# A change to a kernel

A Trainium2 kernel in raw Bass. Each change is traced through the code before it is run; then its result is given, and at the end why.

## The inputs

From the reference program:

~~~python
D_MODEL = 1024
BATCH = 1
SEQ = 256
DEPTH = 2
CHUNK = 64
N_MIXERS = 2
CONV_WIDTH = 31
HGRN_EXPAND = 128
HGRN_HEADS = D_MODEL // HGRN_EXPAND
HEAD_K = HGRN_EXPAND
HEAD_V = D_MODEL // HGRN_HEADS
FFN_DIM = 2816
N_EXPERTS = 8
TOP_K = 2
EXPERT_DIM = 3584
N_EVEN = (DEPTH + 1) // 2
N_ODD = DEPTH // 2
EPS = 1e-6
kernel_name = "hybrid_conformer_hgrn2_moe_trunk"
_drawn_inputs = setup_inputs
def setup_inputs(seed: int = 0) -> dict:
    key = jax.random.key(seed)
    ks = jax.random.split(key, 24)
    d, f32 = D_MODEL, jnp.float32
    def nrm(k, shape, fan_in, scale=1.0):
        return jax.random.normal(k, shape, f32) * (scale * fan_in ** -0.5)
    def gain(k, shape):
        return 1.0 + 0.05 * jax.random.normal(k, shape, f32)
    def bias(k, shape):
        return 0.02 * jax.random.normal(k, shape, f32)
    return {
        "x": jax.random.normal(ks[0], (BATCH, SEQ, d), f32),
        "norm_g": gain(ks[1], (DEPTH, 4, d)),
        "conv_w_in": nrm(ks[2], (N_EVEN, d, 2 * d), d),
        "conv_b_in": bias(ks[3], (N_EVEN, 2 * d)),
        "conv_dw_w": nrm(ks[4], (N_EVEN, CONV_WIDTH, d), CONV_WIDTH),
        "conv_dw_b": bias(ks[5], (N_EVEN, d)),
        "conv_ln_g": gain(ks[6], (N_EVEN, d)),
        "conv_ln_b": bias(ks[7], (N_EVEN, d)),
        "conv_w_out": nrm(ks[8], (N_EVEN, d, d), d),
        "conv_b_out": bias(ks[9], (N_EVEN, d)),
        "hgrn_w_in": nrm(ks[10], (N_ODD, d, 4 * d), d),
        "hgrn_lower_bounds": 0.5 * jax.random.normal(ks[11], (DEPTH, d), f32),
        "hgrn_norm_g": gain(ks[12], (N_ODD, HEAD_V)),
        "hgrn_w_out": nrm(ks[13], (N_ODD, d, d), d),
        "ffn_w_gu": nrm(ks[14], (N_EVEN, d, 2 * FFN_DIM), d),
        "ffn_w_down": nrm(ks[15], (N_EVEN, FFN_DIM, d), FFN_DIM),
        "moe_router": nrm(ks[16], (N_ODD, d, N_EXPERTS), d),
        "moe_w_gu": nrm(ks[17], (N_ODD, N_EXPERTS, d, 2 * EXPERT_DIM), d),
        "moe_w_down": nrm(ks[18], (N_ODD, N_EXPERTS, EXPERT_DIM, d), EXPERT_DIM),
    }
def setup_inputs(seed=0):
    import zlib
    import numpy as np
    out = dict(_drawn_inputs(seed))
    spreads = {}
    factors = {}
    for name, (base, spread) in spreads.items():
        noise = np.random.default_rng([zlib.crc32(name.encode()), seed]).standard_normal(out[name].shape)
        drawn = base * np.exp(spread * noise) if base else spread * noise
        out[name] = __import__('jax').numpy.asarray(drawn.astype(out[name].dtype))
    for name, factor in factors.items():
        out[name] = (out[name] * factor).astype(out[name].dtype)
    return out
~~~

## The kernel

This version passes the check below. Parts that the changes do not touch are left out, as marked.

~~~python
from contextlib import ExitStack
import concourse.bass as bass
from concourse import mybir
F32 = mybir.dt.float32
F32R = mybir.dt.float32r
I32 = mybir.dt.int32
U32 = mybir.dt.uint32
ACT = mybir.ActivationFunctionType
ALU = mybir.AluOpType
AX = mybir.AxisListType
P = 128
EPS = 1e-6
BANK = 512
PIECE = 2048
SCATTER_BANKS = (3, 4, 7, 2)
RAW_RING = 6
SPLIT_RING = 3
def trunk(nc, x, norm_g, conv_w_in, conv_b_in, conv_dw_w, conv_dw_b, conv_ln_g, conv_ln_b,
          conv_w_out, conv_b_out, hgrn_w_in, hgrn_lower_bounds, hgrn_norm_g, hgrn_w_out,
          ffn_w_gu, ffn_w_down, moe_router, moe_w_gu, moe_w_down, out):
    _, S, D = x.shape
    TT = S // P
    KT = D // P
    W = conv_dw_w.shape[1]
    FFN = ffn_w_down.shape[1]
    E = moe_router.shape[2]
    ED = moe_w_down.shape[2]
    HEADS = D // P
    HB = HEADS * TT
    FFN_CHUNK = 256
    FFN_STEPS = FFN // FFN_CHUNK
    MOE_CHUNK = 512
    MOE_STEPS = ED // MOE_CHUNK
    JOBS = 2 * E
    LEVELS = [64, 32, 16, 8, 4, 2, 1]
    assert TT == 2 and KT == 8 and FFN % FFN_CHUNK == 0 and ED % MOE_CHUNK == 0 and FFN_STEPS % 2 == 1
    CONV_IN = 0
    CONV_OUT = CONV_IN + 2 * D * KT * P // (P * PIECE)
    FFN0 = CONV_OUT + D * D // (P * PIECE)
    HGRN_QF = FFN0 + 3 * FFN_STEPS
    HGRN_VG = HGRN_QF + 2 * D * D // (P * PIECE)
    HGRN_OUT = HGRN_VG + 2 * D * D // (P * PIECE)
    MOE = HGRN_OUT + D * D // (P * PIECE)
    EXPERT_PIECES = 6 * MOE_STEPS
    EXPERT_TURNS = EXPERT_PIECES // RAW_RING
    with ExitStack() as ctx:
        def sb(name, shape, dt=F32):
            return ctx.enter_context(nc.sbuf_tensor(name, shape, dt))
        def sem(name):
            return ctx.enter_context(nc.semaphore(name))
# ... lines 51 to 60 left out
        cols = sb("cols", [P, 376])
        ident = sb("ident", [P, P])
        ones = sb("ones", [P, P])
        before = sb("before", [P, P])
# ... lines 65 to 71 left out
        newton = sb("newton", [P, 2, HB])
        lb_t = sb("lb_t", [P, 6, KT])
        lb_c = sb("lb_c", [P, 2, KT])
        logits = sb("logits", [P, TT, E])
        top = sb("top", [P, TT, 8])
        top_i = sb("top_i", [P, TT, 8], U32)
        top_f = sb("top_f", [P, TT, 8])
        chosen = sb("chosen", [P, 2, TT, E])
        sel = sb("sel", [P, TT, E])
        weight = sb("weight", [P, 4, TT])
        place = sb("place", [P, TT, E])
        busiest = sb("busiest", [P, 2])
        router = sb("router", [P, KT, E])
        router_hi = sb("router_hi", [P, KT, E], F32R)
        router_lo = sb("router_lo", [P, KT, E], F32R)
        slot_of = sb("slot_of", [P, TT, JOBS])
        gate_of = sb("gate_of", [P, TT, JOBS])
        tick = sb("tick", [P, 1])
        jobs_n = sb("jobs_n", [P, 1], I32)
        class Cut:
            at = 0
            @classmethod
            def take(cls, n):
                cls.at += n
                assert cls.at <= 17408, cls.at
                return scratch[:, cls.at - n:cls.at]
        Cut.at = 0
        tok = Cut.take(TT * D).rearrange("p (t d) -> p t d", t=TT)
        junk = Cut.take(TT * D)
        Cut.at = 0
        conv_u = Cut.take(KT * (S + W - 1)).rearrange("p (k s) -> p k s", k=KT)
        conv_y = Cut.take(KT * S).rearrange("p (k s) -> p k s", k=KT)
# ... lines 104 to 128 left out
        ysb = Cut.take(D)
        pick = Cut.take(TT * P).rearrange("p (t s) -> p t s", t=TT)
        pick_t = Cut.take(TT * P)
        level_mask = sb("level_mask", [P, len(LEVELS), P], mybir.dt.uint8)
        prow = s_same[:, 0:3 * P].rearrange("p (a b) -> p a b", a=3)
        psum = ctx.enter_context(nc.psum_tensor("psum", [P, 8, BANK], F32))
        LBD = hgrn_lower_bounds.shape[0]
        NG = 0
        B_IN = NG + 8 * KT
        DW_B = B_IN + 2 * KT
        LN_G = DW_B + KT
        LN_B = LN_G + KT
        LB = LN_B + KT
        ROWS0 = LB + LBD * KT
        TAPS = P
        HALF_W = (W + 1) // 2
        def tap_col(w, k):
            a, b = divmod(w, HALF_W)
            return TAPS + a * (HALF_W * KT) + b * KT + k
# ... lines 148 to 150 left out
        piece_used = sem("piece_used")
# ... lines 152 to 214 left out
        pick_turned = sem("pick_turned")
        pick_t_ready = sem("pick_t_ready")
        xg_hi = sem("xg_hi")
        xg_lo = sem("xg_lo")
# ... lines 219 to 222 left out
        moe_ht_lo = sem("moe_ht_lo")
        y_ready = sem("y_ready")
        scattered = sem("scattered")
        acc_added = sem("acc_added")
        moe_done = sem("moe_done")
        out_stored = sem("out_stored")
        block = ctx.enter_context(nc.Block())
        def bank(i, n=1):
            return psum[:, i:i + n, :].rearrange("p b c -> p (b c)")
        @block.sync
        def _(sp):
            def load(p, parts, turns=0):
                if p >= RAW_RING:
                    sp.wait_ge(lo_ready, turns * RAW_RING + (p - RAW_RING + 1))
                for dst, src in parts:
                    sp.dma_start(dst, src).then_inc(raw_loaded[p % RAW_RING], 32 // len(parts))
            def by_channel(p, w, k0, c0, c1=None):
                r = w.rearrange("(k p) n -> p k n", p=P)[:, k0:k0 + 4, :]
                d = raw[:, p % RAW_RING, :].rearrange("p (k n) -> p k n", k=4)
                if c1 is None:
                    return [(d, r[:, :, bass.ds(c0, 512)])]
                return [(d[:, :, 0:256], r[:, :, bass.ds(c0, 256)]), (d[:, :, 256:512], r[:, :, bass.ds(c1, 256)])]
            def by_row(p, w, r0):
                d = raw[:, p % RAW_RING, :].rearrange("p (k n) -> p k n", k=2)
                return [(d, w[bass.ds(r0, 2 * P), :].rearrange("(k p) n -> p k n", p=P))]
# ... lines 248 to 316 left out
        def _(pool):
            nc.gpsimd.memset(ones[:], 1.0).then_inc(consts_ready, 1)
            nc.gpsimd.iota(slot_i[:], pattern=[[1, P]], base=0, channel_multiplier=0)
            nc.gpsimd.iota(slot_p[:], pattern=[[0, 1]], base=0, channel_multiplier=1).then_inc(consts_ready, 1)
            pool.wait_ge(consts_ready, 2)
            nc.gpsimd.affine_select(out=ident[:], in_=ones[:], compare_op=ALU.is_equal, fill=0.0, base=0,
                                    pattern=[[-1, P]], channel_multiplier=1).then_inc(consts_ready, 1)
            nc.gpsimd.affine_select(out=before[:], in_=ones[:], compare_op=ALU.is_gt, fill=0.0, base=0,
                                    pattern=[[1, P]], channel_multiplier=-1).then_inc(consts_ready, 1)
            def load_row(i, src, n):
                if n:
                    pool.wait_ge(row_used[i], n)
                pool.dma_start(row[:, i, 0:src.shape[-1]], src.partition_broadcast(P)).then_inc(row_loaded[i], 16)
            load_row(0, conv_b_out[0], 0)
            load_row(1, norm_g[0, 1], 0)
            pool.dma_start(router[:], moe_router[0].rearrange("(k p) e -> p k e", p=P)).then_inc(small_loaded, 16)
            load_row(0, hgrn_norm_g[0], 1)
            load_row(1, norm_g[0, 3], 1)
            load_row(1, norm_g[1, 1], 2)
            load_row(0, norm_g[1, 2], 2)
            load_row(1, norm_g[1, 3], 3)
        @block.tensor
        def _(pe):
            mm = nc.tensor.matmul
            def wait_hi(p, turns=0):
                pe.wait_ge(hi_ready, turns * RAW_RING + (p + 1))
            def wait_lo(p, turns=0):
                pe.wait_ge(lo_ready, turns * RAW_RING + (p + 1))
            def turn(n, src):
                pe.wait_ge(normed, n + 1)
                for k in range(KT):
                    for t in range(TT):
                        last = nc.tensor.transpose(psum[:, k // 2, (k % 2) * S + t * P:(k % 2) * S + (t + 1) * P],
                                                   src[:, t, k * P:(k + 1) * P], ident[:])
                    if k % 2:
                        last.then_inc(turned, 1)
                pe.wait_ge(turn_lo, 4 * (n + 1))
            def channel_out(p, kh, banks):
                for part, rhss in ((w_hi, (xt_hi, xt_lo)), (w_lo, (xt_hi,))):
                    (wait_hi if part is w_hi else wait_lo)(p)
                    wv = part[:, p % SPLIT_RING, :].rearrange("p (k n) -> p k n", k=4)
                    for kk in range(4):
                        for b in range(4):
                            for rhs in rhss:
                                first = kh == 0 and kk == 0 and b % 2 == 0 and part is w_hi and rhs is xt_hi
                                last = mm(psum[:, banks + b // 2, (b % 2) * S:(b % 2 + 1) * S],
                                          wv[:, kk, b * P:(b + 1) * P], rhs[:, 4 * kh + kk, :],
                                          start=first, stop=kh == 1 and kk == 3 and part is w_lo,
                                          skip_group_check=True)
                last.then_inc(piece_used, 1)
            def token_cols(p, kh, banks, tiles, turns=0):
                for part, lhss in ((w_hi, (xt_hi, xt_lo)), (w_lo, (xt_hi,))):
                    (wait_hi if part is w_hi else wait_lo)(p, turns)
                    wv = part[:, p % SPLIT_RING, :].rearrange("p (k n) -> p k n", k=4)
                    for kk in range(4):
                        for t in range(tiles):
                            for lhs in lhss:
                                last = mm(psum[:, banks[t], :], lhs[:, 4 * kh + kk, t * P:(t + 1) * P], wv[:, kk, :],
                                          start=kh == 0 and kk == 0 and part is w_hi and lhs is xt_hi,
                                          stop=kh == 1 and kk == 3 and part is w_lo)
                last.then_inc(piece_used, 1)
            def token_rows(p, operands, banks, tiles, first, final, turns=0):
                for part in (w_hi, w_lo):
                    (wait_hi if part is w_hi else wait_lo)(p, turns)
                    wv = part[:, p % SPLIT_RING, :].rearrange("p (k n) -> p k n", k=2)
                    for kk in range(2):
                        for t in range(tiles):
                            for i, lhs in enumerate(operands(kk, t)[:2 if part is w_hi else 1]):
                                for half in range(2):
                                    last = mm(psum[:, banks + 2 * t + half, :], lhs,
                                              wv[:, kk, half * BANK:(half + 1) * BANK],
                                              start=first and kk == 0 and part is w_hi and i == 0,
                                              stop=final and kk == 1 and part is w_lo)
                last.then_inc(piece_used, 1)
            def from_xt(k0):
                return lambda k, t: (xt_hi[:, k0 + k, t * P:(t + 1) * P], xt_lo[:, k0 + k, t * P:(t + 1) * P])
# ... lines 393 to 398 left out
            nc.tensor.transpose(psum[:, 4, P + HALF_W * KT:P + HALF_W * KT + n], prow[0:n, 2, :],
                                ident[0:n, 0:n]).then_inc(cols_turned, 1)
            turn(0, tok)
            for c in range(4):
# ... lines 403 to 407 left out
            for k in range(KT):
                last = mm(psum[:, 4, 0:S], ones[:], conv_y[:, k, :], start=k == 0, stop=k == KT - 1)
            last.then_inc(mean_sum, 1)
            pe.wait_ge(conv_squared, 1)
            for k in range(KT):
                last = mm(psum[:, 5, 0:S], ones[:], conv_sq[:, k, :], start=k == 0, stop=k == KT - 1)
            last.then_inc(var_sum, 1)
            pe.wait_ge(conv_lo, 1)
            for n in range(4):
                token_rows(CONV_OUT + n, from_xt(2 * n), 4, TT, n == 0, n == 3)
            turn(1, tok)
            def ffn_turn(c):
                pe.wait_ge(ffn_hid, c + 1)
                for k in range(2):
                    for t in range(TT):
                        last = nc.tensor.transpose(psum[:, 2, k * S + t * P:k * S + (t + 1) * P],
                                                   hid[:, t * 256 + k * P:t * 256 + (k + 1) * P], ident[:])
                last.then_inc(ffn_turned, 1)
            def ffn_hidden(k, t):
                return ht_hi[:, k * S + t * P:k * S + (t + 1) * P], ht_lo[:, k * S + t * P:k * S + (t + 1) * P]
            def ffn_step(j, c, i, opens=False):
                p = FFN0 + 2 + 3 * j
                pe.wait_ge(ffn_hid, c + 1)
                token_cols(p, 0, (0, 1), TT, i)
                ffn_turn(c)
                token_cols(p + 1, 1, (0, 1), TT, i)
                pe.wait_ge(ffn_ht_lo, c + 1)
                token_rows(p + 2, ffn_hidden, 4, TT, opens, False, i)
# ... lines 436 to 451 left out
            def scores(n):
                f = lev[n % 2]
                if n:
                    pe.wait_ge(level_factors, n)
                    pe.wait_ge(level_taken, n)
                cross = n == len(LEVELS) + 1
                for b in range(HEADS if cross else HB):
                    s, t = (2 * b, 2 * b + 1) if cross else (b, b)
                    keys, queries = (f, f) if n else (hk, hq)
                    last = mm(psum[:, 4 + b // 4, (b % 4) * P:(b % 4 + 1) * P], keys[:, s * P:(s + 1) * P],
                              queries[:, t * P:(t + 1) * P], start=True, stop=True)
                last.then_inc(level_scores, 1)
            pe.wait_ge(q_ready, 4)
            for n in range(8):
# ... lines 466 to 475 left out
            for t in range(TT):
                for hd in range(HEADS):
# ... lines 478 to 481 left out
                    last = mm(o, s_same[:, b:b + P], hv[:, t * D + hd * P:t * D + (hd + 1) * P],
                              start=t == 0, stop=True)
            last.then_inc(o_proj, 1)
            turn(3, ho)
            for n in range(4):
# ... lines 487 to 489 left out
            for t in range(TT):
                ops = ((xt_hi, router_hi), (xt_lo, router_hi), (xt_hi, router_lo))
                for i, (a, b) in enumerate(ops):
                    for k in range(KT):
                        last = mm(psum[:, 7, t * E:(t + 1) * E], a[:, k, t * P:(t + 1) * P], b[:, k, :],
                                  start=i == 0 and k == 0, stop=i == 2 and k == KT - 1)
            last.then_inc(logits_done, 1)
            pe.wait_ge(sel_ready, 1)
            mm(psum[:, 6, 0:E], before[:], sel[:, 0, :], start=True, stop=True)
            mm(psum[:, 6, E:2 * E], before[:], sel[:, 1, :], start=True, stop=False)
            mm(psum[:, 6, E:2 * E], ones[:], sel[:, 0, :], start=False, stop=True)
            mm(psum[:, 6, 2 * E:3 * E], ones[:], sel[:, 0, :], start=True, stop=False)
            mm(psum[:, 6, 2 * E:3 * E], ones[:], sel[:, 1, :], start=False, stop=True).then_inc(count_done, 1)
            pe.wait_ge(tables_ready, 1)
            jobs = pe.value_load(jobs_n[0:1, 0:1], min_val=E, max_val=JOBS)
            def moe_turn(n):
                pe.wait_ge(moe_hid, n + 2)
                for k in range(4):
                    last = nc.tensor.transpose(psum[:, 2, k * P:(k + 1) * P], hid[:, k * P:(k + 1) * P], ident[:])
                last.then_inc(moe_turned, 1)
            def slot_hidden(k0):
                return lambda k, t: (ht_hi[:, (k0 + k) * P:(k0 + k + 1) * P],
                                     ht_lo[:, (k0 + k) * P:(k0 + k + 1) * P])
            def moe_step(n, turns, opens=False):
                pe.wait_ge(moe_silu, n + 1)
                for kh in range(2):
                    token_cols(MOE + 4 + kh, kh, (0,), 1, turns)
                moe_turn(n)
                for kh in range(2):
                    token_cols(MOE + 6 + kh, kh, (1,), 1, turns)
                pe.wait_ge(moe_ht_lo, n + 1)
                for kk in range(2):
                    token_rows(MOE + 8 + kk, slot_hidden(2 * kk), 5, 1, opens and kk == 0, False, turns)
            with pe.Fori(0, jobs) as j:
                turns = j * EXPERT_TURNS
                pe.wait_ge(pick_ready, j + 1)
                for k in range(KT):
                    for t in range(TT):
                        last = mm(psum[:, 3 + k // 4, (k % 4) * P:(k % 4 + 1) * P], mx[:, t, k * P:(k + 1) * P],
                                  pick[:, t, :], start=t == 0, stop=t == TT - 1)
                    if k % 4 == 3:
                        last.then_inc(gathered, 1)
                for t in range(TT):
                    last = nc.tensor.transpose(psum[:, 7, t * P:(t + 1) * P], pick[:, t, :], ident[:])
                last.then_inc(pick_turned, 1)
                pe.wait_ge(xg_lo, j * 2 + 2)
                for g in range(2):
                    for kh in range(2):
                        token_cols(MOE + 2 * g + kh, kh, (g,), 1, turns)
                moe_step(j * MOE_STEPS, turns, True)
                with pe.Fori(1, MOE_STEPS - 1) as c:
                    moe_step(j * MOE_STEPS + c, turns + c)
                n = j * MOE_STEPS + (MOE_STEPS - 1)
                moe_turn(n)
                pe.wait_ge(moe_ht_lo, n + 1)
                for kk in range(2):
                    token_rows(MOE + 4 + kk, slot_hidden(2 * kk), 5, 1, False, kk == 1, turns + (MOE_STEPS - 1))
                pe.wait_ge(y_ready, j + 1)
                pe.wait_ge(pick_t_ready, j + 1)
                for t in range(TT):
                    for half in range(2):
                        mm(psum[:, SCATTER_BANKS[2 * t + half], :], pick_t[:, t * P:(t + 1) * P],
                           ysb[:, half * BANK:(half + 1) * BANK], start=True, stop=True).then_inc(scattered, 1)
        @block.scalar
        def _(act):
            fn = nc.scalar.activation
            def hi(p, turns=0):
                act.wait_ge(raw_loaded[p % RAW_RING], turns * 32 + 32 * (p // RAW_RING + 1))
                if p >= SPLIT_RING:
                    act.wait_ge(piece_used, turns * RAW_RING + (p - SPLIT_RING + 1))
                fn(w_hi[:, p % SPLIT_RING, :], raw[:, p % RAW_RING, :], ACT.Copy).then_inc(hi_ready, 1)
            def squares(n, src):
                for t in range(TT):
                    fn(junk[:, t * D:(t + 1) * D], src(t), ACT.Square, accum_out=ssq[:, t:t + 1]).then_inc(
                        squares_ready, 1)
            def take_root(n, width):
                act.wait_ge(variance_ready, n + 1)
                fn(root[:, 0:width], var[:, 0:width], ACT.Sqrt).then_inc(root_ready, 1)
            def turn_hi_part(n, gain):
                for b in range(4):
                    act.wait_ge(turned, 4 * n + b + 1)
                    if gain is None:
                        fn(xt_hi[:, 2 * b:2 * b + 2, :], bank(b).rearrange("p (k s) -> p k s", k=2),
                           ACT.Copy).then_inc(turn_hi, 2)
                    else:
                        for k in (2 * b, 2 * b + 1):
                            fn(xt_hi[:, k, :], psum[:, b, (k % 2) * S:(k % 2 + 1) * S], ACT.Copy,
                               scale=cols[:, gain + k:gain + k + 1]).then_inc(turn_hi, 1)
            def used(p):
                act.wait_ge(piece_used, p + 1)
            act.wait_ge(x_loaded, 16)
            squares(0, lambda t: h[:, t, :])
            take_root(0, TT)
            for p in range(3):
                hi(p)
            act.wait_ge(lb_arg, 1)
            fn(lb_t[:, 2:4, :], lb_t[:, 0:2, :], ACT.Exp).then_inc(lb_exp, 1)
            act.wait_ge(cols_ready, 1)
            turn_hi_part(0, NG)
# ... lines 589 to 600 left out
            act.wait_ge(centred, 1)
            fn(conv_sq[:, :, :], conv_y[:, :, :], ACT.Square).then_inc(conv_squared, 1)
            act.wait_ge(variance_ready, 2)
            fn(conv_t, conv_var, ACT.Sqrt).then_inc(root_ready, 1)
            act.wait_ge(conv_scaled, 1)
            for k in range(KT):
                fn(conv_sq[:, k, :], conv_y[:, k, :], ACT.Silu, scale=cols[:, LN_G + k:LN_G + k + 1],
                   bias=cols[:, LN_B + k:LN_B + k + 1]).then_inc(conv_act, 1)
            act.wait_ge(conv_act, KT)
            fn(xt_hi[:, :, :], conv_sq[:, :, :], ACT.Copy).then_inc(conv_hi, 1)
            hi(CONV_OUT + 2)
            hi(CONV_OUT + 3)
# ... lines 613 to 621 left out
            def ffn_act(c, p):
                fn(act_sb.rearrange("p (t n) -> p t n", t=TT), psum[:, 0:TT, 0:FFN_CHUNK], ACT.Silu).then_inc(
                    ffn_silu, 1)
            def ffn_round(c):
                act.wait_ge(ffn_turned, c + 1)
                fn(ht_hi[:], bank(2), ACT.Copy).then_inc(ffn_ht_hi, 1)
            with act.Fori(0, FFN_STEPS // 2) as i:
                for j in range(2):
                    p = FFN0 + 2 + 3 * j
                    c = i * 2 + j
                    hi(p, i)
                    act.wait_ge(piece_used, i * RAW_RING + (p - 1))
                    act.wait_ge(piece_used, FFN0 + 2)
                    ffn_act(c, p)
                    hi(p + 1, i)
# ... lines 637 to 653 left out
            for c in range(4):
                used(HGRN_QF + 2 * c + 1)
                fn(hq[:, c * 512:(c + 1) * 512], bank(2 * (c % 2)), ACT.Sigmoid).then_inc(qf_sig, 1)
                fn(hk[:, c * 512:(c + 1) * 512], bank(2 * (c % 2) + 1), ACT.Sigmoid).then_inc(qf_sig, 1)
                for p in (HGRN_QF + 4 + 2 * c, HGRN_QF + 5 + 2 * c)[:2 * (c < 3)]:
                    hi(p)
            hi(HGRN_VG + 2)
            act.wait_ge(forget_ready, 1)
            fn(lev[0], lev[0], ACT.Ln).then_inc(log_ready, 1)
            def level(n):
                act.wait_ge(level_arg, n)
                fn(lev[n % 2], lev[n % 2], ACT.Exp).then_inc(level_exp, 1)
            level(1)
            for n in range(1, 8):
# ... lines 668 to 670 left out
                if n % 2:
# ... lines 672 to 674 left out
                    fn(dst[:, :, (c % 2) * 512:(c % 2 + 1) * 512], psum[:, 2 * (c % 2):2 * (c % 2) + 2, :],
                       ACT.Copy).then_inc(vg_out, 1)
            for p in range(HGRN_OUT, HGRN_OUT + 3):
                hi(p)
            act.wait_ge(vg_out, 4)
            fn(hog, hog, ACT.Silu).then_inc(og_ready, 1)
            act.wait_ge(o_proj, 1)
            fn(hsq, bank(0, 4), ACT.Square).then_inc(o_squared, 1)
            take_root(6, HB)
            turn_hi_part(3, None)
            hi(HGRN_OUT + 3)
            used(HGRN_OUT + 3)
            squares(5, lambda t: bank(4 + 2 * t, 2))
            take_root(7, TT)
            act.wait_ge(residual_ready, 3)
            squares(6, lambda t: h[:, t, :])
            take_root(8, TT)
            act.wait_ge(small_loaded, 16)
            fn(router_hi[:], router[:], ACT.Copy).then_inc(router_hi_ready, 1)
            turn_hi_part(4, None)
            act.wait_ge(gate_arg, 1)
            fn(weight[:, 1, :], weight[:, 0, :], ACT.Exp).then_inc(gate_exp, 1)
            act.wait_ge(tables_ready, 1)
            jobs = act.value_load(jobs_n[0:1, 0:1], min_val=E, max_val=JOBS)
            def moe_act(n, p, turns):
                act.wait_ge(piece_used, turns * RAW_RING + (p + 1))
                act.wait_ge(moe_hid, n + 1)
                fn(act_sb, bank(0), ACT.Silu).then_inc(moe_silu, 1)
            def moe_round(n):
                act.wait_ge(moe_turned, n + 1)
                fn(ht_hi[:], bank(2), ACT.Copy).then_inc(moe_ht_hi, 1)
            with act.Fori(0, jobs) as j:
                turns = j * EXPERT_TURNS
                n = j * MOE_STEPS
                act.wait_ge(pick_turned, j + 1)
                fn(pick_t, bank(7)[:, 0:TT * P], ACT.Copy).then_inc(pick_t_ready, 1)
                for b in range(2):
                    act.wait_ge(gathered, j * 2 + b + 1)
                    fn(xt_hi[:, 4 * b:4 * b + 4, 0:P], psum[:, 3 + b, :].rearrange("p (k s) -> p k s", k=4),
                       ACT.Copy).then_inc(xg_hi, 1)
                for p in range(4):
                    hi(MOE + p, turns)
                moe_act(n, MOE + 1, turns)
                with act.Fori(0, MOE_STEPS - 1) as c:
                    t6 = turns + c
                    for p in range(4, 8):
                        hi(MOE + p, t6)
                    moe_round(n + c)
                    moe_act(n + c + 1, MOE + 5, t6)
                    for p in range(8, 10):
                        hi(MOE + p, t6)
                for p in range(2):
                    hi(MOE + 4 + p, turns + (MOE_STEPS - 1))
                moe_round(n + (MOE_STEPS - 1))
                act.wait_ge(piece_used, (turns + (MOE_STEPS - 1)) * RAW_RING + (MOE + 6))
                fn(ysb, bank(5, 2), ACT.Copy).then_inc(y_ready, 1)
            act.wait_ge(moe_done, 1)
            squares(7, lambda t: acc[:, t, :])
            take_root(9, TT)
        @block.vector
        def _(dve):
            v = nc.vector
            steps = [0]
            def step(ins):
                steps[0] += 1
                ins.then_inc(dve_step, 1)
                dve.wait_ge(dve_step, steps[0])
            def lo(p, turns=0):
                dve.wait_ge(hi_ready, turns * RAW_RING + (p + 1))
                v.tensor_tensor(w_lo[:, p % SPLIT_RING, :], raw[:, p % RAW_RING, :],
                                w_hi[:, p % SPLIT_RING, :].bitcast(F32), ALU.subtract).then_inc(lo_ready, 1)
            def inverse_root(n, width, r, va, ro, nw):
                dve.wait_ge(root_ready, n + 1)
                step(v.reciprocal(r, ro))
                step(v.tensor_tensor(nw[0], r, r, ALU.mult))
                step(v.tensor_tensor(nw[1], nw[0], va, ALU.mult))
                step(v.tensor_scalar(nw[0], nw[1], -0.5, 1.5, ALU.mult, ALU.add))
                step(v.tensor_tensor(r, r, nw[0], ALU.mult))
            def row_factor(n, count):
                dve.wait_ge(squares_ready, TT * (count + 1))
                v.tensor_scalar(var[:, 0:TT], ssq[:], 1.0 / D, EPS, ALU.mult, ALU.add).then_inc(variance_ready, 1)
                inverse_root(n, TT, rstd[:, 0:TT], var[:, 0:TT], root[:, 0:TT],
                             [newton[:, i, 0:TT] for i in range(2)])
            def pre_norm():
                for t in range(TT):
                    ins = v.tensor_scalar(tok[:, t, :], h[:, t, :], rstd[:, t:t + 1], None, ALU.mult)
                ins.then_inc(normed, 1)
            def post_norm(src, n):
                dve.wait_ge(row_loaded[1], 16 * (n + 1))
                for t in range(TT):
                    step(v.scalar_tensor_tensor(out=tok[:, t, :], in0=src(t), scalar=rstd[:, t:t + 1],
                                                in1=row[:, 1, :], op0=ALU.mult, op1=ALU.mult))
                for t in range(TT):
                    ins = v.tensor_tensor(h[:, t, :], h[:, t, :], tok[:, t, :], ALU.add)
                ins.then_inc(residual_ready, 1)
                v.memset(tick[:], 0.0).then_inc(row_used[1], 1)
                dve.wait_ge(residual_ready, n + 1)
                dve.wait_ge(row_used[1], n + 1)
            def turn_lo_part(n, gain):
                for b in range(4):
                    if gain is None:
                        dve.wait_ge(turn_hi, KT * n + 2 * b + 2)
                        v.tensor_tensor(xt_lo[:, 2 * b:2 * b + 2, :], bank(b).rearrange("p (k s) -> p k s", k=2),
                                        xt_hi[:, 2 * b:2 * b + 2, :].bitcast(F32), ALU.subtract).then_inc(turn_lo, 1)
                    else:
                        dve.wait_ge(turn_hi, KT * n + 2 * b + 2)
                        for k in (2 * b, 2 * b + 1):
                            ins = v.scalar_tensor_tensor(
                                out=xt_lo[:, k, :], in0=psum[:, b, (k % 2) * S:(k % 2 + 1) * S],
                                scalar=cols[:, gain + k:gain + k + 1], in1=xt_hi[:, k, :].bitcast(F32),
                                op0=ALU.mult, op1=ALU.subtract)
                        ins.then_inc(turn_lo, 1)
# ... lines 787 to 857 left out
            dve.wait_ge(row_loaded[0], 16)
            dve.wait_ge(piece_used, CONV_OUT + 4)
            for t in range(TT):
                v.tensor_tensor(tok[:, t, :], bank(4 + 2 * t, 2), row[:, 0, :], ALU.add).then_inc(
                    (source_half, source_ready)[t], 1)
            dve.wait_ge(source_ready, 1)
# ... lines 864 to 870 left out
            def ffn_mult(c):
                dve.wait_ge(ffn_silu, c + 1)
                v.tensor_tensor(hid.rearrange("p (t n) -> p t n", t=TT), psum[:, 0:TT, FFN_CHUNK:2 * FFN_CHUNK],
                                act_sb.rearrange("p (t n) -> p t n", t=TT), ALU.mult).then_inc(ffn_hid, 1)
            def ffn_rest(c):
                dve.wait_ge(ffn_ht_hi, c + 1)
                v.tensor_tensor(ht_lo[:], bank(2), ht_hi[:].bitcast(F32), ALU.subtract).then_inc(ffn_ht_lo, 1)
            with dve.Fori(0, FFN_STEPS // 2) as i:
                for j in range(2):
# ... lines 880 to 918 left out
            def halves(buf, n):
                length = P if n == len(LEVELS) + 1 else LEVELS[n - 1]
                w = buf.rearrange("p (x two l) -> p x two l", two=2, l=length)
                return w[:, :, 0, :], w[:, :, 1, :], length
            def level_diff(n):
                if n > 2:
                    dve.wait_ge(level_scores, n - 1)
                left, right, length = halves(lev[n % 2], n)
                g_left, g_right, _ = halves(hg, n)
                end = g_left[:, :, length - 1:length].to_broadcast([P, HEADS * S // (2 * length), length])
                v.tensor_tensor(left, end, g_left, ALU.subtract)
                if n == len(LEVELS) + 1:
                    v.tensor_copy(right, g_right).then_inc(level_arg, 1)
                else:
                    v.tensor_tensor(right, g_right, end, ALU.subtract).then_inc(level_arg, 1)
            def level_mult(n):
                dve.wait_ge(level_exp, n)
                left, right, _ = halves(lev[n % 2], n)
                v.tensor_tensor(left, left, halves(hk, n)[0], ALU.mult)
                v.tensor_tensor(right, right, halves(hq, n)[1], ALU.mult).then_inc(level_factors, 1)
            def level_take(n):
# ... lines 940 to 947 left out
                elif n == len(LEVELS) + 1:
                    v.tensor_copy(s_cross, bank(4, 2)).then_inc(level_taken, 1)
                else:
                    v.copy_predicated(dst, level_mask[:, n - 1:n, :].to_broadcast([P, HB, P]), src).then_inc(
# ... lines 952 to 962 left out
            for p in range(HGRN_OUT, HGRN_OUT + 3):
                lo(p)
            dve.wait_ge(og_ready, 1)
            dve.wait_ge(row_loaded[0], 32)
# ... lines 967 to 975 left out
            scale = rstd[:].rearrange("p (b a) -> p b a", a=1).to_broadcast([P, HB, P])
            step(v.tensor_tensor(hq.rearrange(by_head, b=HB), bank(0, 4).rearrange(by_head, b=HB), scale, ALU.mult))
            v.tensor_tensor(hq, hq, hog, ALU.mult).then_inc(normed, 1)
            turn_lo_part(3, None)
            lo(HGRN_OUT + 3)
            row_factor(7, 5)
            post_norm(lambda t: bank(4 + 2 * t, 2), 2)
            row_factor(8, 6)
            dve.wait_ge(row_loaded[0], 48)
            for t in range(TT):
                ins = v.scalar_tensor_tensor(out=mx[:, t, :], in0=h[:, t, :], scalar=rstd[:, t:t + 1],
                                             in1=row[:, 0, :], op0=ALU.mult, op1=ALU.mult)
            ins.then_inc(normed, 1)
            dve.wait_ge(router_hi_ready, 1)
            v.tensor_tensor(router_lo[:], router[:], router_hi[:].bitcast(F32), ALU.subtract).then_inc(router_split, 1)
            v.memset(acc[:, :, :], 0.0).then_inc(acc_added, 1)
            v.memset(tick[:], 0.0).then_inc(moe_hid, 1)
            turn_lo_part(4, None)
            dve.wait_ge(logits_done, 1)
            step(v.tensor_copy(logits[:], psum[:, 7, 0:TT * E].rearrange("p (t e) -> p t e", t=TT)))
            for t in range(TT):
                step(v.max(top[:, t, :], logits[:, t, :]))
                step(v.max_index(top_i[:, t, :], top[:, t, :], logits[:, t, :]))
            step(v.tensor_copy(top_f[:], top_i[:]))
            v.tensor_tensor(weight[:, 0, :], top[:, :, 1], top[:, :, 0], ALU.subtract).then_inc(gate_arg, 1)
            for t in range(TT):
                for rank in range(2):
                    step(v.tensor_scalar(chosen[:, rank, t, :], slot_id[:, 0:E], top_f[:, t, rank:rank + 1], None,
                                         ALU.is_equal))
            v.tensor_tensor(sel[:], chosen[:, 0, :, :], chosen[:, 1, :, :], ALU.add).then_inc(sel_ready, 1)
            dve.wait_ge(gate_exp, 1)
            step(v.tensor_scalar(weight[:, 2, :], weight[:, 1, :], 1.0, None, ALU.add))
            step(v.reciprocal(weight[:, 3, :], weight[:, 2, :]))
            step(v.tensor_tensor(weight[:, 2, :], weight[:, 1, :], weight[:, 3, :], ALU.mult))
            for t in range(TT):
                step(v.tensor_scalar(place[:, t, :], chosen[:, 0, t, :], weight[:, 3, t:t + 1], None, ALU.mult))
                step(v.scalar_tensor_tensor(out=gate_of[:, t, 0:E], in0=chosen[:, 1, t, :],
                                            scalar=weight[:, 2, t:t + 1], in1=place[:, t, :],
                                            op0=ALU.mult, op1=ALU.add))
            v.tensor_copy(gate_of[:, :, E:JOBS], gate_of[:, :, 0:E])
            dve.wait_ge(count_done, 1)
            step(v.scalar_tensor_tensor(out=place[:], in0=psum[:, 6, 0:TT * E].rearrange("p (t e) -> p t e", t=TT),
                                        scalar=1.0, in1=sel[:], op0=ALU.add, op1=ALU.mult))
            v.tensor_scalar(slot_of[:, :, 0:E], place[:], -1.0, None, ALU.add)
            v.tensor_scalar(slot_of[:, :, E:JOBS], place[:], -1.0 - P, None, ALU.add)
            step(v.tensor_reduce(busiest[:, 0:1], psum[:, 6, 2 * E:3 * E], AX.X, ALU.max))
            step(v.tensor_scalar(busiest[:, 1:2], busiest[:, 0:1], float(P), float(E), ALU.is_gt, ALU.mult))
            v.tensor_scalar(jobs_n[:], busiest[:, 1:2], float(E), None, ALU.add).then_inc(tables_ready, 1)
            dve.wait_ge(tables_ready, 1)
            jobs = dve.value_load(jobs_n[0:1, 0:1], min_val=E, max_val=JOBS)
            def moe_mult(n, p, turns):
                dve.wait_ge(moe_silu, n + 1)
                dve.wait_ge(piece_used, turns * RAW_RING + (p + 1))
                v.tensor_tensor(hid, bank(1), act_sb, ALU.mult).then_inc(moe_hid, 1)
            def moe_rest(n):
                dve.wait_ge(moe_ht_hi, n + 1)
                v.tensor_tensor(ht_lo[:], bank(2), ht_hi[:].bitcast(F32), ALU.subtract).then_inc(moe_ht_lo, 1)
            with dve.Fori(0, jobs) as j:
                turns = j * EXPERT_TURNS
                n = j * MOE_STEPS
                for t in range(TT):
                    ins = v.tensor_scalar(pick[:, t, :], slot_id[:], slot_of[:, t, bass.ds(j, 1)], None, ALU.is_equal)
                ins.then_inc(pick_ready, 1)
                for b in range(2):
                    dve.wait_ge(xg_hi, j * 2 + b + 1)
                    v.tensor_tensor(xt_lo[:, 4 * b:4 * b + 4, 0:P],
                                    psum[:, 3 + b, :].rearrange("p (k s) -> p k s", k=4),
                                    xt_hi[:, 4 * b:4 * b + 4, 0:P].bitcast(F32), ALU.subtract).then_inc(xg_lo, 1)
                for p in range(4):
                    lo(MOE + p, turns)
                moe_mult(n, MOE + 3, turns)
                with dve.Fori(0, MOE_STEPS - 1) as c:
                    t6 = turns + c
                    for p in range(4, 8):
                        lo(MOE + p, t6)
                    moe_rest(n + c)
                    for p in range(8, 10):
                        lo(MOE + p, t6)
                    moe_mult(n + c + 1, MOE + 7, t6)
                for p in range(2):
                    lo(MOE + 4 + p, turns + (MOE_STEPS - 1))
                moe_rest(n + (MOE_STEPS - 1))
                for t in range(TT):
                    for half in range(2):
                        i = 2 * t + half
                        dve.wait_ge(scattered, j * 4 + i + 1)
                        dve.wait_ge(acc_added, j * 4 + 1)
                        part = acc[:, t, half * BANK:(half + 1) * BANK]
                        v.scalar_tensor_tensor(out=part, in0=bank(SCATTER_BANKS[i]),
                                               scalar=gate_of[:, t, bass.ds(j, 1)], in1=part,
                                               op0=ALU.mult, op1=ALU.add).then_inc(acc_added, 1)
            v.memset(tick[:], 0.0).then_inc(moe_done, 1)
            dve.wait_ge(moe_done, 1)
            row_factor(9, 7)
            post_norm(lambda t: acc[:, t, :], 3)
_INS = ["x", "norm_g", "conv_w_in", "conv_b_in", "conv_dw_w", "conv_dw_b", "conv_ln_g", "conv_ln_b", "conv_w_out",
        "conv_b_out", "hgrn_w_in", "hgrn_lower_bounds", "hgrn_norm_g", "hgrn_w_out", "ffn_w_gu", "ffn_w_down",
        "moe_router", "moe_w_gu", "moe_w_down"]
def kernel(**inputs):
    import numpy as np
    from concourse import bacc
    from concourse.bass_utils import run_bass_kernel_spmd
    nc = bacc.Bacc("TRN2", target_bir_lowering=False, num_devices=1)
    arrays, args = {}, []
    for name in _INS:
        a = np.ascontiguousarray(inputs[name])
        arrays[f"in_{name}"] = a
        args.append(nc.dram_tensor(f"in_{name}", a.shape, mybir.dt.from_np(a.dtype), kind="ExternalInput").ap())
    out = nc.dram_tensor("out", inputs["x"].shape, F32, kind="ExternalOutput").ap()
# ... lines 1085 to 1088 left out
~~~

## The check

Each version is built for the chip and then run in the instruction-level simulator with its race detector on. The run must end, and the outputs must be finite and agree with the reference within bounds. A version can fail by a data race, a semaphore race, a deadlock, NaN or inf, wrong values, a read of memory that it has not written, or a refusal by the build. The simulator fills memory that was never written with NaN and refuses most reads of bytes that still belong to an earlier tile.

## Change 1, to the kernel above

~~~diff
--- before.py
+++ after.py
@@ -84,8 +84,8 @@
         router = sb("router", [P, KT, E])
         router_hi = sb("router_hi", [P, KT, E], F32R)
         router_lo = sb("router_lo", [P, KT, E], F32R)
-        slot_of = sb("slot_of", [P, TT, JOBS])
-        gate_of = sb("gate_of", [P, TT, JOBS])
+        slot_of = sb("slot_of", [P, TT, JOBS + 1])
+        gate_of = sb("gate_of", [P, TT, JOBS + 1])
         tick = sb("tick", [P, 1])
         jobs_n = sb("jobs_n", [P, 1], I32)
         class Cut:
@@ -520,8 +520,7 @@
                 pe.wait_ge(moe_ht_lo, n + 1)
                 for kk in range(2):
                     token_rows(MOE + 8 + kk, slot_hidden(2 * kk), 5, 1, opens and kk == 0, False, turns)
-            with pe.Fori(0, jobs) as j:
-                turns = j * EXPERT_TURNS
+            def gather(j):
                 pe.wait_ge(pick_ready, j + 1)
                 for k in range(KT):
                     for t in range(TT):
@@ -529,27 +528,37 @@
                                   pick[:, t, :], start=t == 0, stop=t == TT - 1)
                     if k % 4 == 3:
                         last.then_inc(gathered, 1)
-                for t in range(TT):
-                    last = nc.tensor.transpose(psum[:, 7, t * P:(t + 1) * P], pick[:, t, :], ident[:])
-                last.then_inc(pick_turned, 1)
-                pe.wait_ge(xg_lo, j * 2 + 2)
-                for g in range(2):
-                    for kh in range(2):
-                        token_cols(MOE + 2 * g + kh, kh, (g,), 1, turns)
-                moe_step(j * MOE_STEPS, turns, True)
-                with pe.Fori(1, MOE_STEPS - 1) as c:
-                    moe_step(j * MOE_STEPS + c, turns + c)
-                n = j * MOE_STEPS + (MOE_STEPS - 1)
-                moe_turn(n)
-                pe.wait_ge(moe_ht_lo, n + 1)
-                for kk in range(2):
-                    token_rows(MOE + 4 + kk, slot_hidden(2 * kk), 5, 1, False, kk == 1, turns + (MOE_STEPS - 1))
+            def scatter(j):
                 pe.wait_ge(y_ready, j + 1)
                 pe.wait_ge(pick_t_ready, j + 1)
                 for t in range(TT):
                     for half in range(2):
                         mm(psum[:, SCATTER_BANKS[2 * t + half], :], pick_t[:, t * P:(t + 1) * P],
                            ysb[:, half * BANK:(half + 1) * BANK], start=True, stop=True).then_inc(scattered, 1)
+            gather(0)
+            with pe.Fori(0, jobs) as j:
+                turns = j * EXPERT_TURNS
+                pe.wait_ge(xg_lo, j * 2 + 2)
+                for kh in range(2):
+                    token_cols(MOE + kh, kh, (0,), 1, turns)
+                scatter(j)
+                for kh in range(2):
+                    token_cols(MOE + 2 + kh, kh, (1,), 1, turns)
+                pe.wait_ge(acc_added, j * 4 + 5)
+                for t in range(TT):
+                    last = nc.tensor.transpose(psum[:, 7, t * P:(t + 1) * P], pick[:, t, :], ident[:])
+                last.then_inc(pick_turned, 1)
+                moe_step(j * MOE_STEPS, turns, True)
+                with pe.Fori(1, MOE_STEPS - 1) as c:
+                    moe_step(j * MOE_STEPS + c, turns + c)
+                n = j * MOE_STEPS + (MOE_STEPS - 1)
+                moe_turn(n)
+                gather(j + 1)
+                pe.wait_ge(moe_ht_lo, n + 1)
+                for kk in range(2):
+                    token_rows(MOE + 4 + kk, slot_hidden(2 * kk), 5, 1, False, kk == 1, turns + (MOE_STEPS - 1))
+            pe.wait_ge(xg_lo, jobs * 2 + 2)
+            scatter(jobs)
         @block.scalar
         def _(act):
             fn = nc.scalar.activation
@@ -703,31 +712,44 @@
             def moe_round(n):
                 act.wait_ge(moe_turned, n + 1)
                 fn(ht_hi[:], bank(2), ACT.Copy).then_inc(moe_ht_hi, 1)
-            with act.Fori(0, jobs) as j:
-                turns = j * EXPERT_TURNS
-                n = j * MOE_STEPS
-                act.wait_ge(pick_turned, j + 1)
-                fn(pick_t, bank(7)[:, 0:TT * P], ACT.Copy).then_inc(pick_t_ready, 1)
+            def gather_round(j):
                 for b in range(2):
                     act.wait_ge(gathered, j * 2 + b + 1)
                     fn(xt_hi[:, 4 * b:4 * b + 4, 0:P], psum[:, 3 + b, :].rearrange("p (k s) -> p k s", k=4),
                        ACT.Copy).then_inc(xg_hi, 1)
-                for p in range(4):
+            def take_output(j):
+                act.wait_ge(piece_used, j * EXPERT_PIECES + MOE)
+                fn(ysb, bank(5, 2), ACT.Copy).then_inc(y_ready, 1)
+            def moe_split_step(n, turns, between=None):
+                for p in range(4, 8):
+                    if p == 6 and between:
+                        between()
                     hi(MOE + p, turns)
+                moe_round(n)
+                moe_act(n + 1, MOE + 5, turns)
+                for p in range(8, 10):
+                    hi(MOE + p, turns)
+            gather_round(0)
+            with act.Fori(0, jobs) as j:
+                turns = j * EXPERT_TURNS
+                n = j * MOE_STEPS
+                def turned_pick():
+                    act.wait_ge(pick_turned, j + 1)
+                    fn(pick_t, bank(7)[:, 0:TT * P], ACT.Copy).then_inc(pick_t_ready, 1)
+                hi(MOE, turns)
+                hi(MOE + 1, turns)
+                take_output(j)
+                hi(MOE + 2, turns)
+                hi(MOE + 3, turns)
                 moe_act(n, MOE + 1, turns)
-                with act.Fori(0, MOE_STEPS - 1) as c:
-                    t6 = turns + c
-                    for p in range(4, 8):
-                        hi(MOE + p, t6)
-                    moe_round(n + c)
-                    moe_act(n + c + 1, MOE + 5, t6)
-                    for p in range(8, 10):
-                        hi(MOE + p, t6)
+                moe_split_step(n, turns, turned_pick)
+                with act.Fori(1, MOE_STEPS - 1) as c:
+                    moe_split_step(n + c, turns + c)
                 for p in range(2):
                     hi(MOE + 4 + p, turns + (MOE_STEPS - 1))
                 moe_round(n + (MOE_STEPS - 1))
-                act.wait_ge(piece_used, (turns + (MOE_STEPS - 1)) * RAW_RING + (MOE + 6))
-                fn(ysb, bank(5, 2), ACT.Copy).then_inc(y_ready, 1)
+                gather_round(j + 1)
+            take_output(jobs)
             act.wait_ge(moe_done, 1)
             squares(7, lambda t: acc[:, t, :])
             take_root(9, TT)
@@ -990,6 +1012,7 @@
             v.tensor_tensor(router_lo[:], router[:], router_hi[:].bitcast(F32), ALU.subtract).then_inc(router_split, 1)
             v.memset(acc[:, :, :], 0.0).then_inc(acc_added, 1)
             v.memset(tick[:], 0.0).then_inc(moe_hid, 1)
+            v.memset(pick_t, 0.0).then_inc(pick_t_ready, 1)
             turn_lo_part(4, None)
             dve.wait_ge(logits_done, 1)
             step(v.tensor_copy(logits[:], psum[:, 7, 0:TT * E].rearrange("p (t e) -> p t e", t=TT)))
@@ -1009,13 +1032,15 @@
             step(v.tensor_tensor(weight[:, 2, :], weight[:, 1, :], weight[:, 3, :], ALU.mult))
             for t in range(TT):
                 step(v.tensor_scalar(place[:, t, :], chosen[:, 0, t, :], weight[:, 3, t:t + 1], None, ALU.mult))
-                step(v.scalar_tensor_tensor(out=gate_of[:, t, 0:E], in0=chosen[:, 1, t, :],
+                step(v.scalar_tensor_tensor(out=gate_of[:, t, 1:E + 1], in0=chosen[:, 1, t, :],
                                             scalar=weight[:, 2, t:t + 1], in1=place[:, t, :],
                                             op0=ALU.mult, op1=ALU.add))
-            v.tensor_copy(gate_of[:, :, E:JOBS], gate_of[:, :, 0:E])
+            v.tensor_copy(gate_of[:, :, E + 1:JOBS + 1], gate_of[:, :, 1:E + 1])
             dve.wait_ge(count_done, 1)
             step(v.scalar_tensor_tensor(out=place[:], in0=psum[:, 6, 0:TT * E].rearrange("p (t e) -> p t e", t=TT),
                                         scalar=1.0, in1=sel[:], op0=ALU.add, op1=ALU.mult))
+            v.memset(slot_of[:, :, JOBS:JOBS + 1], -1.0)
+            v.memset(gate_of[:, :, 0:1], 0.0)
             v.tensor_scalar(slot_of[:, :, 0:E], place[:], -1.0, None, ALU.add)
             v.tensor_scalar(slot_of[:, :, E:JOBS], place[:], -1.0 - P, None, ALU.add)
             step(v.tensor_reduce(busiest[:, 0:1], psum[:, 6, 2 * E:3 * E], AX.X, ALU.max))
@@ -1030,31 +1055,17 @@
             def moe_rest(n):
                 dve.wait_ge(moe_ht_hi, n + 1)
                 v.tensor_tensor(ht_lo[:], bank(2), ht_hi[:].bitcast(F32), ALU.subtract).then_inc(moe_ht_lo, 1)
-            with dve.Fori(0, jobs) as j:
-                turns = j * EXPERT_TURNS
-                n = j * MOE_STEPS
+            def make_pick(j):
                 for t in range(TT):
                     ins = v.tensor_scalar(pick[:, t, :], slot_id[:], slot_of[:, t, bass.ds(j, 1)], None, ALU.is_equal)
                 ins.then_inc(pick_ready, 1)
+            def gather_rest(j):
                 for b in range(2):
                     dve.wait_ge(xg_hi, j * 2 + b + 1)
                     v.tensor_tensor(xt_lo[:, 4 * b:4 * b + 4, 0:P],
                                     psum[:, 3 + b, :].rearrange("p (k s) -> p k s", k=4),
                                     xt_hi[:, 4 * b:4 * b + 4, 0:P].bitcast(F32), ALU.subtract).then_inc(xg_lo, 1)
-                for p in range(4):
-                    lo(MOE + p, turns)
-                moe_mult(n, MOE + 3, turns)
-                with dve.Fori(0, MOE_STEPS - 1) as c:
-                    t6 = turns + c
-                    for p in range(4, 8):
-                        lo(MOE + p, t6)
-                    moe_rest(n + c)
-                    for p in range(8, 10):
-                        lo(MOE + p, t6)
-                    moe_mult(n + c + 1, MOE + 7, t6)
-                for p in range(2):
-                    lo(MOE + 4 + p, turns + (MOE_STEPS - 1))
-                moe_rest(n + (MOE_STEPS - 1))
+            def add_output(j):
                 for t in range(TT):
                     for half in range(2):
                         i = 2 * t + half
@@ -1064,6 +1075,36 @@
                         v.scalar_tensor_tensor(out=part, in0=bank(SCATTER_BANKS[i]),
                                                scalar=gate_of[:, t, bass.ds(j, 1)], in1=part,
                                                op0=ALU.mult, op1=ALU.add).then_inc(acc_added, 1)
+            def moe_rest_step(n, turns, before_up=None, before_down=None):
+                for p in range(4, 8):
+                    if p == 6 and before_up:
+                        before_up()
+                    lo(MOE + p, turns)
+                moe_rest(n)
+                if before_down:
+                    before_down()
+                for p in range(8, 10):
+                    lo(MOE + p, turns)
+                moe_mult(n + 1, MOE + 7, turns)
+            make_pick(0)
+            gather_rest(0)
+            with dve.Fori(0, jobs) as j:
+                turns = j * EXPERT_TURNS
+                n = j * MOE_STEPS
+                def next_pick():
+                    dve.wait_ge(pick_turned, j + 1)
+                    make_pick(j + 1)
+                for p in range(4):
+                    lo(MOE + p, turns)
+                add_output(j)
+                moe_rest_step(n, turns, lambda: moe_mult(n, MOE + 3, turns), next_pick)
+                with dve.Fori(1, MOE_STEPS - 1) as c:
+                    moe_rest_step(n + c, turns + c)
+                for p in range(2):
+                    lo(MOE + 4 + p, turns + (MOE_STEPS - 1))
+                moe_rest(n + (MOE_STEPS - 1))
+                gather_rest(j + 1)
+            add_output(jobs)
             v.memset(tick[:], 0.0).then_inc(moe_done, 1)
             dve.wait_ge(moe_done, 1)
             row_factor(9, 7)
~~~

### Trace

1. The hunks, in order.
 - `slot_of`, `gate_of`: JOBS to JOBS + 1 (17) columns.
 - PE: the job body becomes `gather(j)` (banks 3, 4) and `scatter(j)` (banks 3, 4, 7, 2). `gather(0)` goes first, `scatter(j)` handles the previous job, the pick transposes (bank 7) follow a new wait on `acc_added`, and `gather(j + 1)` ends the job. `scatter(jobs)` follows the loop.
 - ACT: `gather_round`, `take_output` (banks 5, 6 to `ysb`), `moe_split_step` with `turned_pick`; tail `take_output(jobs)`.
 - DVE tables: `memset(pick_t)` with `pick_t_ready`; `gate_of` shifts one column; column 16 of `slot_of` and column 0 of `gate_of` are memset.
 - DVE loop: `make_pick`, `gather_rest`, `add_output`, `moe_rest_step`, with new positions for `moe_mult(n)` and the next pick.

2. Table indices. MOE_STEPS = 3584/512 = 7, EXPERT_PIECES = 42, EXPERT_TURNS = 7, E = 8, JOBS = 16. `add_output(j)` adds job j-1 and reads `gate_of[:, t, j]`: column 0 is 0.0, columns 1..8 hold experts 0..7, columns 9..16 the copy. `make_pick(j + 1)` reads `slot_of` columns up to 8 or 16. Column 8 is `place - 1 - P`, column 16 is -1.0, so the extra pick for jobs = 16 is all zeros; its gathered result is never used in either case. The widest index is 16 in a width of 17. Do the two memsets reach DVE's own readers? They lie before `step(v.tensor_reduce(...))`, later steps and `dve.wait_ge(tables_ready, 1)`, on a FIFO engine. Every column has a writer before it is read.

3. The dummy job 0. `take_output(0)` waits for `piece_used >= MOE`, the count after all earlier pieces, and ACT has passed `tables_ready`. Is bank 5 or 6 unwritten or being written? `token_rows` for HGRN_OUT covers banks 4..7 in full (post_norm reads `bank(4 + 2 * t, 2)`), and the count matmuls replace 24 columns of bank 6; DVE's reads of them end before `tables_ready`. So `ysb` is finite. `pick_t` is zero, the scatter gives zeros, the gate is 0.0, and `acc` stays 0. No NaN source appears.

4. The early `memset(pick_t, 0.0)`. `pick_t` lies in the shared scratch, and the overlay lines are partly left out. Could an earlier owner still be live? By that point DVE has finished `row_factor(8, 6)`, so ACT's squares 5 and 6 and their writes to `junk` are done; HGRN_OUT's pieces were read by `post_norm(..., 2)`, so PE is past `turn(3, ho)` and past the HGRN matmuls. What runs beside it is `turn(4)` on `mx`, the router split, and `xt_hi`; `mx` must be apart from `pick_t`, since the old loop used both together. No printed access to old scratch is pending.

5. `pick_t_ready` now has two incrementing engines. Value 1 is DVE's memset. ACT's first increment waits for `pick_turned >= 1`, which PE gives after `scatter(0)` passed `pick_t_ready >= 1`. So 1 can come only from the memset, and `turned_pick` of trip j gives j + 2. `scatter(j)` waiting for j + 1 therefore sees the transpose made in trip j-1. At the end `scatter(jobs)` waits jobs + 1. The overwrite of `pick_t` in trip j follows the transposes, which follow `scatter(j)` in PE program order; the Trainium skill states that matmuls start and complete in that order.

6. PSUM banks around the scatter. Trip j: PE waits `xg_lo >= 2j + 2`, so ACT and DVE are done with banks 3 and 4. Bank 7's previous reader is `turned_pick`, covered by `pick_t_ready >= j + 1`; initially logits, read before `sel_ready`. Bank 2's last readers are `moe_round` and `moe_rest` of the previous step 6, covered by `moe_ht_lo`. After the scatter, PE waits `acc_added >= 4j + 5`: one from the memset plus 4(j + 1), so all four banks have been read before bank 7 is transposed into, bank 2 is turned into and banks 3, 4 are gathered into. Meanwhile pieces 2 and 3 write bank 1 and ACT reads bank 0. The PSUM bank rule of the Trainium skill is kept.

7. `ysb` and banks 5, 6. The first `token_rows` of job j comes after `scatter(j)`, which waited `y_ready >= j + 1`, so the output was copied out. `take_output(j)` waits `42j + MOE`, all pieces of the previous jobs: for j = 1 that is the old `(0 + 6) * 6 + MOE + 6 = MOE + 42`. Overwriting `ysb` in trip j + 1 waits for pieces that PE finishes after `scatter(j)`. Ordered on both sides.

8. Does the first step of a trip lock? ACT: hi 0, 1, take_output, hi 2 (needs MOE), hi 3 (MOE + 1), `moe_act(n, MOE + 1)` (MOE + 2), hi 4 (MOE + 2), hi 5 (MOE + 3), `turned_pick`, hi 6 (MOE + 4), hi 7 (MOE + 5). DVE: lo 0..3, `add_output`, lo 4, 5, `moe_mult(n)`, lo 6, 7. PE: pieces 0, 1, scatter, 2, 3, wait acc_added, transposes, wait moe_silu, pieces 4, 5, moe_turn.
 Before the scatter PE needs hi/lo 0, 1 and `take_output` only. Pieces 2, 3 need hi 3, which needs piece 0 used. `add_output` needs lo 3 and the scatter, both available. hi 5 needs piece 2, reached before PE's acc_added wait. Pieces 4, 5 need lo 4, 5, which precede `moe_mult`; `moe_turn` needs `moe_hid >= n + 2`, given by that `moe_mult` on pieces 2, 3. hi 7 needs piece 4, already used. No cycle. The loader's piece order is unaltered.

9. The moved pick. `next_pick` waits `pick_turned >= j + 1`, after both `gather(j)` and the transposes have read `pick`; `gather(j + 1)` waits `pick_ready >= j + 2`, and next_pick sits in step 0, well before. Middle steps c = 1..5 keep the old order: lo 4..7, rest, lo 8, 9, mult.

10. Is `xt` overwritten too soon at the end of a trip? `moe_step` with c = 5 issues the last `token_cols` of the job. Then come `moe_turn(n)` and `gather(j + 1)`; `gathered` fires after those matmuls, so ACT's `xt_hi` and DVE's `xt_lo` writes follow every reader. ACT reaches `gather_round` after `moe_round(n + 6)`, DVE after `moe_rest(n + 6)`, and PE waits only for `moe_ht_lo` before the last rows: no loop. Banks 0 and 1 for the next trip are free, because that `moe_turn` waited `moe_hid >= n + 8`, behind `moe_silu >= n + 7`.

11. The tail. `jobs` comes from each engine's own value_load. PE waits `xg_lo >= 2*jobs + 2`, supplied by the last `gather_rest`; `take_output(jobs)` gets MOE + 42*jobs; `add_output(jobs)` expects `acc_added >= 4*jobs + 1`, and the four parts end before `moe_done`. The extra gather leaves nothing waiting.

12. Operands: the memsets are DVE writes to SBUF, and growth is 16 bytes per partition. The riskiest new access is the scatter into banks 3, 4, 7, 2 inside the next trip; `pe.wait_ge(acc_added, j * 4 + 5)` closes it against the transposes and gathers. The remaining doubt is the unseen scratch overlay under `pick_t`. The forecast is a pass.

Verdict before the run: it passes the check (chance of passing: 86 in 100).

### Result

The version passed the check.

## Why change 1 passed

A near version failed with a data race:

~~~text
PsumBankConflict: PSUM bank conflict (core 0): PE WRITE(psum) and the earlier DVE READ(psum) both use PSUM bank 3, partitions 0-31, and nothing orders them: the earlier instruction is DVE instruction #1117 and engine PE is only synchronized with DVE instructions through #1116.
Prior Instruction I-4516 : DVE TensorTensor wait:S[xg_hi]>=R[DVE_tmp_4513] out=[dt.float32r@xt_lo_set:[[2048, 128], [256, 4], [1, 128]]] in=[dt.float32@psum_set+1536:[[4096, 128], [1, 512]], dt.float32@xt_hi_set:[[2048, 128], [256, 4], [1, 128]]] op=AluOpType.subtract  update:S[xg_lo]++1
[cut]
~~~

From that version to this one:

~~~diff
--- before.py
+++ after.py
@@ -558,4 +558,5 @@
                 for kk in range(2):
                     token_rows(MOE + 4 + kk, slot_hidden(2 * kk), 5, 1, False, kk == 1, turns + (MOE_STEPS - 1))
+            pe.wait_ge(xg_lo, jobs * 2 + 2)
             scatter(jobs)
         @block.scalar
~~~

The easiest place to break is the new tail. The last trip's `gather(j + 1)` fills banks 3 and 4, which ACT and then DVE read. `scatter(jobs)` then overwrites them, since `SCATTER_BANKS` is (3, 4, 7, 2).

Inside the loop, `pe.wait_ge(xg_lo, j * 2 + 2)` orders this. After the loop it is `pe.wait_ge(xg_lo, jobs * 2 + 2)`, met when the last `gather_rest` has made both reads: two increments for each of jobs + 1 gathers.

The near version lacks exactly that line. Its message shows the DVE subtract into `xt_lo_set` reading `psum_set+1536`; 1536/512 is bank 3, and this is the b = 0 half of `gather_rest`. The PE write is not named; it is likely the first matmul of `scatter(jobs)`, as the trip's own scatter has its wait. PE is synchronized through #1116, likely the `moe_rest` subtract reached through `moe_ht_lo`.

`y_ready` does not help: `take_output(jobs)` follows ACT's `gather_round`, which orders ACT's reads but not DVE's.

The deciding rule comes from the message and the PSUM page: two engines' accesses to one bank and quadrant must be ordered. On the chip the page says such an overlap raises `PSUM_COLLISION`; not run here.

The trace in hindsight. The forecast was right. Step 6 decided it for the loop, tying "banks 3 and 4" to `xg_lo >= 2j + 2`. Step 11 found the tail wait and its supplier, but treated it as a matter of counts and did not say that it guards bank 3 and 4 reads.

Step 8, "hi/lo 0, 1 and `take_output` only", is false: PE also needs `xg_lo >= 2j + 2` and `pick_t_ready >= j + 1`. Both come from the setup or the previous trip, so no cycle follows.

Step 10, "PE waits only for `moe_ht_lo` before the last rows", is false: `gather(j + 1)` waits for `pick_ready >= j + 2`, and `token_rows` for `hi_ready` and `lo_ready`, all raised earlier.

Step 1, "`gather(j + 1)` ends the job", is false of PE: the wait on `moe_ht_lo` and the last two `token_rows` follow it, as step 10 has it.

Step 4 rested partly on left-out scratch lines; the pass settles that doubt for the simulator.

To carry over. When a loop is software-pipelined and its last stage moves behind the loop, check that each PSUM bank wait guarding that stage inside the loop is repeated before the tail copy, for every engine that reads the bank.
